# A change to a kernel

A Trainium2 kernel in Tile. Each change is traced through the code before it is run; then its result is given, and at the end why.

## The inputs

From the reference program:

~~~python
D_MODEL = 1024
BATCH = 1
SEQ = 256
DEPTH = 2
HEAD_DIM = 64
NSA_HEADS = 8
NSA_GROUPS = 2
CMP_BLOCK = 32
CMP_STRIDE = 16
CMP_HIDDEN = 256
SEL_BLOCK = 64
SEL_TOPK = 8
NSA_WINDOW = 512
SWA_HEADS = 8
SWA_GROUPS = 2
SWA_WINDOW = 128
FOX_HEADS = 8
FOX_GATE_BIAS = 3.0
Q_BLOCK = 128
REL_BUCKETS = 32
REL_MAX_DIST = 128
D_FF = 2816
N_BRANCH = 3
LN_EPS = 1e-5
DN_ALPHA = (2 * DEPTH) ** 0.25
DN_BETA = (8 * DEPTH) ** -0.25
W_A = NSA_HEADS * HEAD_DIM
KV_A = NSA_GROUPS * HEAD_DIM
W_B = SWA_HEADS * HEAD_DIM
KV_B = SWA_GROUPS * HEAD_DIM
W_C = FOX_HEADS * HEAD_DIM
D_IN = W_A + 6 * KV_A + 3 * NSA_HEADS + W_B + 2 * KV_B + 3 * W_C + FOX_HEADS
N_MIXERS = 2
SSD_D_INNER = 2 * D_MODEL
SSD_HEAD_DIM = 64
SSD_N_HEADS = SSD_D_INNER // SSD_HEAD_DIM
SSD_N_GROUPS = 4
SSD_HEADS_PER_GROUP = SSD_N_HEADS // SSD_N_GROUPS
SSD_D_STATE = 128
SSD_D_CONV = 4
SSD_CHUNK = 128
SSD_CONV_DIM = SSD_D_INNER + 2 * SSD_N_GROUPS * SSD_D_STATE
ATT_HEAD_DIM = 64
ROPE_THETA = 500000.0
def setup_inputs(seed=0):
    out = dict(first_inputs(seed))
    for name, value in second_inputs(seed + 1).items():
        if name != "x":
            out[name + "_2"] = value
    return out
def setup_inputs(seed=0):
    import zlib
    import numpy as np
    out = dict(_drawn_inputs(seed))
    spreads = {}
    factors = {'cmp_pe_k': 28.302,
     'cmp_pe_v': 5.167,
     'swa_sinks': 7.675,
     'fox_b_f': 39.64,
     'b_gate': 51.826,
     'ssd_conv_b_2': 3.151,
     'ssd_d_2': 30.103,
     'ssd_norm_w_2': 5.033,
     'moe_b_router_group_2': 18.366,
     'moe_b_router_expert_2': 6.492}
    for name, (base, spread) in spreads.items():
        noise = np.random.default_rng([zlib.crc32(name.encode()), seed]).standard_normal(out[name].shape)
        drawn = base * np.exp(spread * noise) if base else spread * noise
        out[name] = jnp.asarray(drawn.astype(out[name].dtype))
    for name, factor in factors.items():
        out[name] = (out[name] * factor).astype(out[name].dtype)
    return out
~~~

## The kernel

This version passes the check below. Parts that the changes do not touch are left out, as marked.

~~~python
import math
from contextlib import ExitStack, contextmanager
import numpy as np
import concourse.bass as bass
import concourse.tile as tile
from concourse import mybir
from concourse._compat import with_exitstack
F32 = mybir.dt.float32
F32R = mybir.dt.float32r
I32 = mybir.dt.int32
AF = mybir.ActivationFunctionType
ALU = mybir.AluOpType
AX = mybir.AxisListType
PSUM = bass.MemoryType.PSUM
D = 1024
# ... lines 16 to 22 stand in the diff
TAIL = 4
MTAIL = 4
SC2 = 2
DTAIL = 2
W2 = 4
F = 2816
DEPTH = 2
ALPHA = float((2 * DEPTH) ** 0.25)
LN_EPS = 1e-5
RMS_EPS = 1e-5
NEG = -1e30
TWO_PI = (6.28125, 0.0019350051879882812, 3.0199159819e-07)
PI_DOWN = 3.1415925
@with_exitstack
def tile_stack(ctx: ExitStack, tc: tile.TileContext, a: dict, out: bass.AP):
    nc = tc.nc
    def pool(name, bufs, space=bass.MemoryType.SB, side=None):
        return tc.tile_pool(name=name, bufs=bufs, space=space, side=side, reuse_waits="tile")
    const = ctx.enter_context(pool(name="const", bufs=1))
    wraw = ctx.enter_context(pool(name="wraw", bufs=NRAW))
    whl = ctx.enter_context(pool(name="whl", bufs=NSPLIT))
    xp = ctx.enter_context(pool(name="xp", bufs=1))
    def raw_tile(shape, name="w"):
        return wraw.tile(shape, F32, tag="w", name=name)
    behind = {}
    order = mybir.DependencyInfo(mybir.DependencyClass.NoSync, mybir.DependencyReason.DATA)
    def split_tile(shape):
        t = whl.tile([128, 2] + list(shape[1:]), F32R, tag="w8", name="whl")
        return t[:, 0], t[:, 1]
    def follow(x, *before):
        for y in before:
            if y is not None:
# ... lines 55 to 65 left out
    def split(w, shape):
        hi, lo = split_tile(shape)
        after_norm(nc.scalar.activation(out=hi, in_=w, func=AF.Copy),
                   nc.vector.tensor_tensor(out=lo, in0=w, in1=hi.bitcast(F32), op=ALU.subtract))
        return hi, lo
    def xh(c, t=None):
        return X["h"][:, :, c, :] if t is None else X["h"][:, t, c, :]
    def xl(c, t=None):
        return X["l"][:, :, c, :] if t is None else X["l"][:, t, c, :]
    def acc_half(accs, t, wh, wl, mh, ml, first, last):
        for hf in range(2):
            hs = slice(hf * 512, (hf + 1) * 512)
            mm3(accs[t][hf], mh[:, t * 128:(t + 1) * 128], ml[:, t * 128:(t + 1) * 128], wh[:, hs], wl[:, hs], first=first, last=last, skip=True)
    def acc_second(accs, c, n, wh, wl, mh, ml):
        for t in range(2):
            acc_half(accs, t, wh, wl, mh, ml, first=(c == 0), last=(c == n - 1))
    def acc_tiles(p, name, tags=None):
        return [[p.tile([128, 512], F32, tag=(tags or name) + str(2 * t + hf), name=f"{name}{2 * t + hf}") for hf in range(2)] for t in range(2)]
    def tail_half(accs, ks):
        def f(t):
            ts = slice(t * 128, (t + 1) * 128)
            for hf in range(2):
                hs = slice(hf * 512, (hf + 1) * 512)
                for n, (wh, wl, mh, ml) in enumerate(ks):
                    mm3(accs[t][hf], mh[:, ts], ml[:, ts], wh[:, hs], wl[:, hs], first=False, last=(n == len(ks) - 1), skip=True)
        return f
    def project_group(tiles, ws):
        for c in range(KC):
            for i, (wh, wl, n) in enumerate(ws):
                mm3(tiles[i // 2][0:n, i % 2, :], wh[:, c], wl[:, c], xh(c), xl(c),
                    first=(c == 0 and i % 2 == 0), last=(c == KC - 1), skip=True)
        return [tiles[i // 2][:, i % 2, :] for i in range(len(ws))]
    def load_cols(src, c0, n=256):
        t = raw_tile([128, KC, n])
        behind["load"] = nc.sync.dma_start(out=t, in_=src[:, c0:c0 + n].rearrange("(c p) m -> p c m", p=128))
        return t
    def load_rows(src, r0, n=2):
        t = raw_tile([128, n, D])
        nc.sync.dma_start(out=t, in_=src[r0 * 128:(r0 + n) * 128, :].rearrange("(c p) m -> p c m", p=128))
        return t
    def mm3(o, wh, wl, xh, xl, first, last, skip=False):
        nc.tensor.matmul(out=o, lhsT=wh, rhs=xh, start=first, stop=False, skip_group_check=skip)
        nc.tensor.matmul(out=o, lhsT=wh, rhs=xl, start=False, stop=False, skip_group_check=skip)
        return nc.tensor.matmul(out=o, lhsT=wl, rhs=xh, start=False, stop=last, skip_group_check=skip)
# ... lines 110 to 112 left out
    nc.vector.memset(ones, 1.0 / D)
# ... lines 114 to 121 left out
    def load_params(pp, pq):
        rows = []
        for name, pat in prow:
            ap = a[name].rearrange(pat, p=128)
            rows.append((name, ap, ap.shape[0]))
        base = 0
        stage = []
        for i in range(2):
            t = pp.tile([128, 128], F32, tag="prow", name=f"prow{i}")
            nc.vector.memset(t, 0.0)
            stage.append(t)
# ... lines 133 to 151 left out
    X = {}
    def x_tile(key, shape=(128, 2, KC, 128), dtype=F32R):
        return xp.tile(list(shape), dtype, tag="x" + key, name="x" + key)
    X["k"] = xp.tile([128, 2, D], F32, tag="xk", name="xk")
    def new_x():
        X["h"], X["l"] = x_tile("h"), x_tile("l")
    def turn_x(trp, t, hf, src, tag):
        ps = trp.tile([128, 4, 128], F32, tag=tag, name="xps")
        for c in range(4):
            nc.tensor.transpose(ps[:, c, :], src[:, c * 128:(c + 1) * 128], ident)
        cs = slice(hf * 4, hf * 4 + 4)
        return (nc.scalar.activation(out=X["h"][:, t, cs, :], in_=ps, func=AF.Copy),
                nc.vector.tensor_tensor(out=X["l"][:, t, cs, :], in0=ps, in1=X["h"][:, t, cs, :].bitcast(F32), op=ALU.subtract))
    last_tanh = []
    def tanh(out, in_, **kw):
        last_tanh[:-3] = []
        last_tanh.append(nc.scalar.activation(out=out, in_=in_, func=AF.Tanh, **kw))
# ... lines 169 to 172 left out
    def warm(out, n, after):
        for _ in range(n):
            x = nc.tensor.matmul(out=out, lhsT=ones, rhs=ones.unsqueeze(1).to_broadcast([128, 2, 128]), start=True, stop=True,
                                 skip_group_check=True)
            tc.add_manual_dep(x.ins, after.ins.name, order, reason="clock")
    def spread(ap):
        return ap.unsqueeze(0).to_broadcast([128, ap.shape[0]])
    def by_rows(ap):
        return ap.rearrange("p (k f) -> p f k", k=4)
    def finish(accs, last, scale, g, b, trp, tag="tr", room=None, dealt=False, was_dealt=False, write=None, loaded=False, before=(None, None)):
        behind["act0"], behind["dve0"] = before
        with pool(name="lnt", bufs=2) as tmp, ExitStack() as own:
            if room is not None:
                room = own.enter_context(pool(name="lnr", bufs=1, side=room))
                gb = room.tile([128, 2, D], F32, name="gb")
                r = room.tile([128, 2, D], F32, name="lnx")
            else:
                gb = raw_tile([128, 2, D], "gb")
                r = X["k"]
            for i, p in enumerate((g, b)):
# ... lines 193 to 197 left out
            if write is None:
# ... lines 199 to 207 left out
            def summed(t, hf):
                hs = slice(hf * 512, (hf + 1) * 512)
                k, z = X["k"][:, t, hs], r[:, t, hs]
                if was_dealt:
                    dve(V.scalar_tensor_tensor(out=flat(z), in0=by_rows(k), scalar=ALPHA * scale, in1=flat(accs[t][hf]), op0=ALU.mult, op1=ALU.add))
                else:
                    dve(V.scalar_tensor_tensor(out=z, in0=k, scalar=ALPHA * scale, in1=accs[t][hf], op0=ALU.mult, op1=ALU.add))
                dve(V.bn_stats(out=sm[t][0][:, hf * 6:hf * 6 + 6], in_=z))
            def centred(t):
# ... lines 217 to 223 left out
                for hf in range(2):
                    hs = slice(hf * 512, (hf + 1) * 512)
                    dve(V.scalar_tensor_tensor(out=r[:, t, hs], in0=r[:, t, hs], scalar=mv[:, 0:1], in1=gb[:, 0, hs], op0=ALU.subtract, op1=ALU.mult))
# ... lines 227 to 229 left out
            def scaled(t, hf):
                hs = slice(hf * 512, (hf + 1) * 512)
                y, bias, rs = r[:, t, hs], gb[:, 1, hs], sm[t][2]
                k = y if write is not None else X["k"][:, t, hs]
# ... lines 234 to 237 left out
                if write is not None:
# ... lines 239 to 246 left out
            if write is None:
# ... lines 248 to 252 left out
            if write is None:
# ... lines 254 to 262 left out
    def ffn(w1, w2, g, b, setup=None):
        NG = F // 256
        with pool(name="accps", bufs=1, space=PSUM) as aps, pool(name="gups", bufs=1, space=PSUM) as gps, \
                pool(name="trps", bufs=2, space=PSUM) as trp, pool(name="ffnt", bufs=2) as tmp:
            if setup is not None:
                setup = setup(trp)
            raw, hs, marked = {}, {}, []
            def load(G):
                for q in range(2):
                    t = raw_tile([128, 4, 2, 256])
                    for i in range(2):
                        c0 = i * F + G * 256
                        nc.sync.dma_start(out=t[:, :, i, :], in_=w1[q * 512:(q + 1) * 512, c0:c0 + 256].rearrange("(c p) m -> p c m", p=128))
                    raw[G, q] = t
                raw[G, 2] = load_rows(w2, 2 * G)
            def gate_up(G):
# ... lines 279 to 282 left out
                ws = []
                for k in range(0, KC, 2):
                    w = raw[G, k // 4][:, k % 4:k % 4 + 2].rearrange("p c i m -> p c (i m)")
                    hi, lo = split(w, [128, 2, 512])
                    ws += [(hi[:, i, :], lo[:, i, :]) for i in range(2)]
                turns = [(k, t) for t in range(2) for k in range(KC)] if G == 0 else [(k, t) for k in range(KC) for t in range(2)]
                for k, t in turns:
                    mm3(gu[:, t, :], xh(k, t), xl(k, t), *ws[k], first=(k == 0), last=(k == KC - 1), skip=True)
# ... lines 291 to 297 left out
            def turned(G, e):
                ps = trp.tile([128, 2, S], F32, tag="tr", name="hT")
# ... lines 300 to 303 left out
                hl = tmp.tile([128, 2, S], F32R, tag="hlo", name="hlo", bufs=3)
# ... lines 305 to 308 left out
            def down(G):
                hh, hl = hs.pop(G)
                return [split(raw[G, 2][:, j, :], [128, D]) + (hh[:, j, :], hl[:, j, :]) for j in range(2)]
            load(0)
            for G in range(NG):
# ... lines 314 to 324 left out
                if G == 1:
                    two = [aps.tile([128, 2, 512], F32, tag=f"acc{t}", name=f"acc{t}") for t in range(2)]
                    accs = [[a_[:, hf, :] for hf in range(2)] for a_ in two]
# ... lines 328 to 369 left out
    def setup_mix(pp, pq):
# ... lines 371 to 397 left out
        ps = pq.tile([16, TW], F32, tag="tr", name="ptr")
# ... lines 399 to 405 left out
        ts = [bias_tile(pp, h, nc.gpsimd, 8) for h in range(8)]
# ... lines 407 to 411 left out
    def token_mix(l):
        w_in, w_gate, w_out = a["w_in"][l], a["w_gate"][l], a["w_out"][l]
        with ExitStack() as st:
# ... lines 415 to 420 left out
            pop = st2.enter_context(pool(name="pop", bufs=2, space=PSUM))
            def load(src, c0, n=256):
                t = raw_tile([128, KC, n])
                nc.sync.dma_start(out=t, in_=src[:, c0:c0 + n].rearrange("(c p) m -> p c m", p=128))
                return t
# ... lines 426 to 468 left out
            def branch_gate(r):
                gt = ap_.tile([128, 2, D], F32, tag="gt", name="gt", bufs=1)
                for hf in range(2):
# ... lines 472 to 474 left out
                    ws = []
# ... lines 476 to 489 left out
            def branch_out(r, w, pair, oh, ol, gt, done=None):
                for q in range(2):
                    t = raw_tile([128, 4, 512])
                    cs = slice(q * 512, q * 512 + 512)
# ... lines 494 to 498 left out
                    ws = []
# ... lines 500 to 503 left out
                    for i in range(2):
                        ts = slice(i * 128, (i + 1) * 128)
# ... lines 506 to 515 left out
            gt = branch_gate(0)
            t = load(w_in, 512)
            ws = []
# ... lines 519 to 523 left out
            for n, ps in enumerate(project_group([pps.tile([128, 2, S], F32, tag="pp", name="pp") for _ in range(2)], ws)):
# ... lines 525 to 531 left out
            def compress_load(i, nm):
                w1 = a[f"cmp_{nm}_w1"][l].rearrange("(h i d) m -> h d i m", h=2, d=64)
                ts = []
# ... lines 535 to 542 left out
            def compress(i, ts):
                hp4 = scp.tile([128, 256], F32, tag="sc", name="hid4")
                for k in range(16):
                    o = k % 4 * 32
                    nc.tensor.matmul(out=hp4[o:o + 32], lhsT=blk[:, i, k, :], rhs=ts[k // 8][:, k % 8, :], start=(k < 4), stop=(k >= 12),
                                     skip_group_check=True, tile_position=(0, o))
# ... lines 549 to 562 left out
                hT = wk.tile([128, 2, 2, 4, 32], F32, tag="hidT", name="hidT", bufs=1)
# ... lines 564 to 568 left out
            ts, w2 = compress_load(0, "k")
            hT = compress(0, ts)
# ... lines 571 to 589 left out
            ts, w2 = compress_load(1, "v")
            hT = compress(1, ts)
# ... lines 592 to 623 left out
                s = wk.tile([128, 2, 4, 32], F32, tag="cs", name="cs", bufs=1)
# ... lines 625 to 719 left out
            gt = branch_gate(1)
# ... lines 721 to 753 left out
            gt = branch_gate(2)
# ... lines 755 to 757 left out
            accs = acc_tiles(acp, "macc")
            mh = [ap_.tile([128, 4, S], F32R, tag=k, name="mh", bufs=n) for k, n in (("q", 2), ("ka", 1))]
            ml = [ap_.tile([128, 4, S], F32R, tag=k, name="ml", bufs=n) for k, n in (("q", 2), ("kb", 1))]
            def done(q, t):
# ... lines 762 to 764 left out
                ts = slice(t * 128, (t + 1) * 128)
# ... lines 766 to 777 left out
    DI, HS, GS = 2048, 32, 4
# ... lines 779 to 795 left out
        ps = pp.tile([128, S], F32, tag="pp", name="pp")
# ... lines 797 to 808 left out
    def ssd(g, b):
        w_in, w_out = a["ssd_w_in_2"][0], a["ssd_w_out_2"][0]
        with ExitStack() as st:
# ... lines 812 to 832 left out
            ts = [load_cols(w_in, DI + 2048 + i * 256) for i in range(2)]
            early = [acp.tile([128, 2, S], F32, tag=f"sacc{i}", name="early") for i in range(2)]
            for c, ps in enumerate(project_group(early, [cols(t, k * 128) for t in ts for k in range(2)])):
                conv(ps, 16 + c, bc[:, 0, c, :])
            t = raw_tile([128, KC, 32])
# ... lines 838 to 850 left out
            nc.vector.tensor_tensor(out=da, in0=dt, in1=arow.unsqueeze(1).to_broadcast([128, 2, HS]), op=ALU.mult)
# ... lines 852 to 855 left out
            nc.tensor.matmul(out=ps, lhsT=da[:, 0, :], rhs=tri, start=True, stop=False, skip_group_check=True)
            nc.tensor.matmul(out=ps[:, 128:256], lhsT=da[:, 1, :], rhs=tri[:, 0:128], start=False, stop=True, skip_group_check=True)
# ... lines 858 to 860 left out
            cs = big.tile([128, 2, HS], F32, name="cs")
# ... lines 862 to 865 left out
            nc.vector.tensor_copy(out=cs, in_=ps)
# ... lines 867 to 881 left out
            def mix(j, xs, csb, y):
                e = wk.tile([128, 2, 384], F32, tag="e", name="e")
                for k in range(2):
                    h = 2 * j + k
                    nc.scalar.activation(out=e[:, k, 0:256], in_=csb[:, h % 4, :], func=AF.Relu, bias=cs[:, 0, h:h + 1], scale=-1.0)
                    nc.scalar.activation(out=e[:, k, 256:384], in_=csb[:, h % 4, 128:256], func=AF.Relu, bias=cs[:, 1, h:h + 1], scale=-1.0)
                nc.scalar.activation(out=e, in_=e, func=AF.Exp, scale=-1.0)
                nc.vector.tensor_tensor(out=e, in0=e, in1=cbm[:, j // 4, :].unsqueeze(1).to_broadcast([128, 2, 384]), op=ALU.mult)
# ... lines 890 to 893 left out
                nc.vector.tensor_tensor(out=xr, in0=pt.rearrange("p i (h d) -> p i h d", h=2),
                                        in1=dth[:, :, 2 * j:2 * j + 2].unsqueeze(3).to_broadcast([128, 2, 2, 64]), op=ALU.mult)
                yp = yps.tile([128, S], F32, tag="y", name="yp")
                for part in range(2):
                    for k in range(2):
                        o = yp[k * 64:k * 64 + 64]
                        if part == 0:
                            nc.tensor.matmul(out=o, lhsT=xr[:, 0, k, :], rhs=e[:, k, 0:256], start=True, stop=False, skip_group_check=True)
                        else:
                            nc.tensor.matmul(out=o[:, 128:256], lhsT=xr[:, 1, k, :], rhs=e[:, k, 256:384], start=False, stop=True,
                                             skip_group_check=True)
                nc.vector.scalar_tensor_tensor(out=y, in0=xs, scalar=dcol[:, j:j + 1], in1=yp, op0=ALU.mult, op1=ALU.add)
            accs = acc_tiles(acp, "sacc")
            parts = {}
            rows = {}
            def normed(k, y):
# ... lines 910 to 914 left out
                ms = late.tile([128, S], F32, tag="ms", name="ms", bufs=1)
                nc.vector.tensor_scalar(out=ms, in0=ps, scalar1=2.0, scalar2=None, op0=ALU.mult)
                rs = rsqrt_tile(late, ms, eps_r)
                for j in range(4):
                    nc.vector.scalar_tensor_tensor(out=y[:, j, :], in0=y[:, j, :], scalar=col("ssd_norm_w_2", 4 * k + j), in1=rs,
                                                   op0=ALU.mult, op1=ALU.mult)
                    yh = late.tile([128, S], F32R, tag="yh", name="yh", bufs=5 + TAIL)
                    yl = late.tile([128, S], F32R, tag="yl", name="yl", bufs=5 + TAIL)
                    nc.scalar.activation(out=yh, in_=y[:, j, :], func=AF.Copy)
                    nc.vector.tensor_tensor(out=yl, in0=y[:, j, :], in1=yh.bitcast(F32), op=ALU.subtract)
                    parts[4 * k + j] = (yh, yl)
            def out_w(j):
                if j % 2 == 0:
                    rows[0] = load_rows(w_out, j)
                return split(rows[0][:, j % 2, :], [128, D]) + parts.pop(j)
            for k in range(GS):
                y = late.tile([128, 4, S], F32, tag="yg", name="yg")
                for i in range(2):
                    csb = wk.tile([128, 4, S], F32, tag="csb", name="csb")
                    p = 2 * k + i
                    nc.scalar.dma_start(out=csb, in_=csd[4 * p:4 * p + 4, :].unsqueeze(0).to_broadcast([128, 4, S]))
                    tx = load_cols(w_in, DI + p * 256)
                    if p == 4:
                        behind["early"] = behind["load"]
                    tz = load_cols(w_in, p * 256)
                    for c in range(2):
# ... lines 941 to 950 left out
                        if 0 < k < 3:
                            acc_second(accs, j - 4, 16, *out_w(j - 4))
# ... lines 953 to 955 left out
            for j in range(8, 16 - TAIL):
                acc_second(accs, j, 16, *out_w(j))
# ... lines 958 to 961 left out
            finish(accs, tail_half(accs, tail), 1.0, g, b, trp, room="left", dealt=True, loaded=True)
    def dilated(g_, b_):
        wq, wo = a["attn_w_qkv_2"][0], a["attn_w_o_2"][0]
        with ExitStack() as st:
# ... lines 966 to 974 left out
            pop = st2.enter_context(pool(name="pop", bufs=1, space=PSUM))
# ... lines 976 to 982 left out
            nc.scalar.dma_start(out=pi, in_=a["positions_2"].to_broadcast([128, S]))
# ... lines 984 to 988 left out
            nc.vector.tensor_scalar(out=kk, in0=kk, scalar1=12582912.0, scalar2=None, op0=ALU.subtract)
# ... lines 990 to 1004 left out
            def load128(c0):
                t = raw_tile([128, KC, 128])
                behind["load"] = nc.sync.dma_start(out=t, in_=wq[:, c0:c0 + 128].rearrange("(c p) m -> p c m", p=128))
                return t
            def rope(ps, scale, dst=None, kz=None):
                f = wk.tile([128, S], F32, tag="rf", name="rf")
                nc.scalar.activation(out=f, in_=ps, func=AF.Copy, scale=scale)
# ... lines 1012 to 1016 left out
                if dst is not None:
                    nc.vector.tensor_tensor(out=dst, in0=f, in1=t, op=ALU.add)
                else:
                    for k in range(2):
                        pr = slice(k * 64, k * 64 + 64)
                        nc.vector.tensor_tensor(out=kz[pr, k, :], in0=f[pr], in1=t[pr], op=ALU.add)
            kzs = []
            for i in range(6):
# ... lines 1025 to 1027 left out
                kzs.append(kz)
            def heads(j):
                qs, ks, vs = [], [], []
                for p in range(3):
                    c0 = p * 1536 + j * 128
                    if j == 2 and p == 0:
                        behind["early"] = behind["load"]
# ... lines 1035 to 1040 left out
                    nc.scalar.activation(out=f, in_=ps, func=AF.Copy)
# ... lines 1042 to 1046 left out
                    qs.append(q)
                    ks.append(kz)
                    vs.append(v)
                return qs, ks, vs
            def attention(j, qs, ks, vs, scp, ptp, pop):
                pts = []
                for k in range(2):
                    m = wk.tile([128, 16], F32, tag="m", name="m")
                    ss = []
                    for p in range(3):
# ... lines 1057 to 1060 left out
                        for i, (sl, bs) in enumerate(((slice(0, 128), masks[:, p, 128:256]), (slice(128, 384), masks[:, p, :]))):
# ... lines 1062 to 1064 left out
                        ss.append(s)
                    for p in range(3):
                        for i, sl in enumerate((slice(0, 128), slice(128, 384))):
# ... lines 1068 to 1073 left out
                    for p in range(3):
                        for i, sl in enumerate((slice(0, 128), slice(128, 384))):
# ... lines 1076 to 1080 left out
                        nc.scalar.activation(out=pT, in_=pt, func=AF.Copy)
                        js.append(pT)
                    pts.append(js)
                po = pop.tile([128, S], F32, tag="po", name="po")
                for p in range(3):
                    for part in range(2):
                        for k in range(2):
                            o = po[k * 64:k * 64 + 64]
                            v = vs[p][:, part, k * 64:k * 64 + 64]
                            if part == 0:
                                nc.tensor.matmul(out=o, lhsT=v, rhs=pts[k][p][:, 0:256], start=(p == 0), stop=False, skip_group_check=True)
                            else:
                                nc.tensor.matmul(out=o[:, 128:256], lhsT=v, rhs=pts[k][p][:, 256:384], start=False, stop=(p == 2),
                                                 skip_group_check=True)
                nc.scalar.activation(out=oh[:, j, :], in_=po, func=AF.Copy)
                nc.vector.tensor_tensor(out=ol[:, j, :], in0=po, in1=oh[:, j, :].bitcast(F32), op=ALU.subtract)
            for j in range(3):
                attention(j, *heads(j), scp, ptp, pop)
# ... lines 1099 to 1101 left out
            acp = st.enter_context(pool(name="dacc", bufs=1, space=PSUM))
            accs = acc_tiles(acp, "dacc")
            with pool(name="scp2", bufs=SC2, space=PSUM) as scp, pool(name="ptp2", bufs=3 - SC2, space=PSUM) as ptp, \
                    pool(name="pop2", bufs=1, space=PSUM) as pop:
                rows = {}
                def out_w(j):
                    if j % 2 == 0:
                        rows[0] = load_rows(wo, j)
                    return split(rows[0][:, j % 2, :], [128, D]) + (oh[:, j, :], ol[:, j, :])
                attention(3, *parts, scp, ptp, pop)
                for j in range(4 - DTAIL):
                    acc_second(accs, j, 4, *out_w(j))
                ops = [out_w(j) for j in range(4 - DTAIL, 4)]
            st3.close()
# ... lines 1116 to 1122 stand in the diff
    rb = const.tile([128, DEPTH, 36], F32, name="rb")
    def setup_moe():
        nc.gpsimd.dma_start(out=iota, in_=a["c_iota"])
        for l in range(DEPTH):
            for h in range(2):
                nc.gpsimd.dma_start(out=rw[:, l, h * 4:h * 4 + 4, 0:4], in_=a["moe_w_router_group_2"][l][h * 512:(h + 1) * 512, :].rearrange("(p k) m -> p k m", k=4))
                nc.gpsimd.dma_start(out=rw[:, l, h * 4:h * 4 + 4, 4:36], in_=a["moe_w_router_expert_2"][l][h * 512:(h + 1) * 512, :].rearrange("(p k) m -> p k m", k=4))
            nc.gpsimd.dma_start(out=rb[:, l, 0:4], in_=spread(a["moe_b_router_group_2"][l]))
            nc.gpsimd.dma_start(out=rb[:, l, 4:36], in_=spread(a["moe_b_router_expert_2"][l]))
        yield
    def router_parts(rp, l):
        rs = rp.tile([128, KC, 72], F32R, name="rs")
        follow(nc.scalar.activation(out=rs[:, :, 0:36], in_=rw[:, l], func=AF.Copy), behind["act"])
        follow(nc.vector.tensor_tensor(out=rs[:, :, 36:72], in0=rw[:, l], in1=rs[:, :, 0:36].bitcast(F32), op=ALU.subtract), behind["dve"])
        return rs
    def moe(l, g_, b_, rs, write=False):
        w_g, w_u, w_d = a["moe_w_gate_2"][l], a["moe_w_up_2"][l], a["moe_w_down_2"][l]
        with ExitStack() as st:
            acp = st.enter_context(pool(name="eacc", bufs=1, space=PSUM))
            accs = acc_tiles(acp, "eacc")
# ... lines 1143 to 1145 left out
            mp = st3.enter_context(pool(name="em", bufs=2, space=PSUM))
            st4 = st.enter_context(ExitStack())
            ahead = [st4.enter_context(pool(name=f"ahead{i}", bufs=1)) for i in range(AHEAD)]
            gup = st4.enter_context(pool(name="egu", bufs=1, space=PSUM))
            def T(shape, name, dtype=F32):
                return rt.tile(shape, dtype, name=name)
            turn = [-1]
            slots = [(s[0], int(s[1:] or 0)) for s in ORDER[l].split()]
            pt = mp.tile([128, 2, 72], F32, tag="m", name="lgp")
            for t in range(2):
                for c in range(KC):
                    nc.tensor.matmul(out=pt[:, t, :], lhsT=xh(c, t), rhs=rs[:, c, :], start=(c == 0 and t == 0), stop=False, skip_group_check=True)
                    nc.tensor.matmul(out=pt[:, t, 0:36], lhsT=xl(c, t), rhs=rs[:, c, 0:36], start=False, stop=(c == KC - 1 and t == 1), skip_group_check=True)
# ... lines 1159 to 1161 left out
            nc.vector.tensor_tensor(out=lo, in0=pt[:, :, 36:72], in1=rb[:, l, :].unsqueeze(1).to_broadcast([128, 2, 36]), op=ALU.add)
# ... lines 1163 to 1169 left out
                nc.vector.tensor_copy(out=f, in_=ix)
                return v, f
            gv, gi = top(lg[:, :, 0:8], "g")
            far = T([128, 2, 4], "far")
            for i in range(2):
                nc.vector.tensor_scalar(out=far[:, i, :], in0=iota[:, 0:4], scalar1=gi[:, i, 0:1], scalar2=-3.0e38,
                                        op0=ALU.not_equal, op1=ALU.mult)
            lm = T([128, 2, NE], "lm")
            nc.vector.tensor_tensor(out=lm.rearrange("p i (g j) -> p i g j", g=4), in0=lg[:, :, 8:40].rearrange("p i (g j) -> p i g j", g=4),
                                    in1=far.unsqueeze(3).to_broadcast([128, 2, 4, 8]), op=ALU.add)
            ev, ei = top(lm, "e")
            mk = T([128, 2, NE], "mk")
            for i in range(2):
# ... lines 1183 to 1189 stand in the diff
            nc.tensor.matmul(out=ps[:, 1, :], lhsT=tri[:, 0:128], rhs=mk[:, 1, :], start=True, stop=False)
            nc.tensor.matmul(out=ps[:, 1, :], lhsT=allones, rhs=mk[:, 0, :], start=False, stop=True)
            nc.tensor.matmul(out=ps[:, 2, :], lhsT=allones, rhs=mk[:, 0, :], start=True, stop=False)
            x = nc.tensor.matmul(out=ps[:, 2, :], lhsT=allones, rhs=mk[:, 1, :], start=False, stop=True)
            warm(gup.tile([128, HID], F32, tag="u", name="idle")[:, 0:256], W2, x)
            rk = T([128, 2, NE], "rk")
            nc.vector.tensor_tensor(out=rk, in0=ps[:, 0:2, :], in1=mk, op=ALU.mult)
            nc.vector.tensor_scalar(out=rk, in0=rk, scalar1=-1.0, scalar2=None, op0=ALU.add)
            gt = T([128, 2, NE], "gt")
            def weights():
                ge = T([128, 2, 4], "ge")
                nc.vector.tensor_tensor(out=ge, in0=lg[:, :, 0:4], in1=gv[:, :, 0:1].to_broadcast([128, 2, 4]), op=ALU.subtract)
                nc.scalar.activation(out=ge, in_=ge, func=AF.Exp)
                gw = T([128, 2], "gw")
                nc.vector.reduce_sum(out=gw, in_=ge, axis=AX.X)
                nc.vector.reciprocal(out=gw, in_=gw)
                w2 = T([128, 2, 2], "w2")
                nc.vector.tensor_tensor(out=w2, in0=ev[:, :, 0:2], in1=ev[:, :, 0:1].to_broadcast([128, 2, 2]), op=ALU.subtract)
                nc.scalar.activation(out=w2, in_=w2, func=AF.Exp)
                wsum = T([128, 2], "wsum")
                nc.vector.reduce_sum(out=wsum, in_=w2, axis=AX.X)
                nc.vector.reciprocal(out=wsum, in_=wsum)
                nc.vector.tensor_tensor(out=wsum, in0=wsum, in1=gw, op=ALU.mult)
                nc.vector.tensor_tensor(out=w2, in0=w2, in1=wsum.unsqueeze(2).to_broadcast([128, 2, 2]), op=ALU.mult)
                g1 = T([128, 2, NE], "g1")
                for i in range(2):
                    for k, g in enumerate((gt, g1)):
                        nc.vector.tensor_scalar(out=g[:, i, :], in0=iota[:, 0:NE], scalar1=ei[:, i, k:k + 1], scalar2=w2[:, i, k:k + 1],
                                                op0=ALU.is_equal, op1=ALU.mult)
                nc.vector.tensor_tensor(out=gt, in0=gt, in1=g1, op=ALU.add)
# ... lines 1220 to 1223 left out
            gtb = T([128, 2, 8], "gtb")
            def beyond():
                nov = T([128, NE], "nov")
                fst = T([128, NE], "fst")
                nc.vector.tensor_scalar(out=nov, in0=cnt, scalar1=float(CAP), scalar2=None, op0=ALU.is_gt)
                for k in (2, 3):
                    nc.vector.scalar_tensor_tensor(out=nov, in0=cnt, scalar=float(k * CAP), in1=nov, op0=ALU.is_gt, op1=ALU.add)
# ... lines 1231 to 1233 left out
                nc.vector.tensor_tensor(out=fst, in0=fst, in1=nov, op=ALU.subtract)
# ... lines 1235 to 1237 left out
                ibv = iota[:, 0:NOV].unsqueeze(2).to_broadcast(bs)
                nc.vector.tensor_tensor(out=s2, in0=ibv, in1=fst.unsqueeze(1).to_broadcast(bs), op=ALU.subtract)
                nc.vector.tensor_scalar(out=sel, in0=s2, scalar1=0.0, scalar2=None, op0=ALU.is_ge)
                lt2 = T([128, NOV, NE], "lt2")
                nc.vector.tensor_tensor(out=lt2, in0=s2, in1=nov.unsqueeze(1).to_broadcast(bs), op=ALU.is_lt)
                nc.vector.tensor_tensor(out=sel, in0=sel, in1=lt2, op=ALU.mult)
                nc.vector.tensor_scalar(out=s2, in0=s2, scalar1=float(CAP), scalar2=float(CAP), op0=ALU.mult, op1=ALU.add)
                nc.vector.tensor_tensor(out=s2, in0=s2, in1=sel, op=ALU.mult)
                base = T([128, NOV], "base")
                nc.vector.reduce_sum(out=base, in_=s2, axis=AX.X)
                nc.vector.tensor_tensor(out=lt2, in0=sel, in1=iota[:, 0:NE].unsqueeze(1).to_broadcast(bs), op=ALU.mult)
                nc.vector.reduce_sum(out=fb[:, 0:NOV], in_=lt2, axis=AX.X)
                nc.vector.tensor_copy(out=ib, in_=fb[0:1, :])
                nc.vector.memset(rkb, 0.0)
                nc.vector.memset(gtb, 0.0)
                for i in range(2):
                    for src, dst in ((rk, rkb), (gt, gtb)):
                        nc.vector.tensor_tensor(out=lt2, in0=sel, in1=src[:, i, :].unsqueeze(1).to_broadcast(bs), op=ALU.mult)
                        nc.vector.reduce_sum(out=dst[:, i, 0:NOV], in_=lt2, axis=AX.X)
                    nc.vector.tensor_tensor(out=rkb[:, i, 0:NOV], in0=rkb[:, i, 0:NOV], in1=base, op=ALU.subtract)
            done = {}
            def first_copy(k):
                return nc.vector.tensor_copy if k == 0 else (lambda out, in_: nc.scalar.activation(out=out, in_=in_, func=AF.Copy))
            def phase(*ins):
                for x in ins:
                    if done.get("pe") is not None:
# ... lines 1264 to 1287 stand in the diff
                for h in range(2):
                    for w, o in ((wg, gps), (wu, ups)):
                        for c in range(4):
                            for e in range(n):
                                ms.append(nc.tensor.matmul(
                                    out=o[e * CAP:(e + 1) * CAP], lhsT=xg[:, h * 4 + c, e * CAP:(e + 1) * CAP],
                                    rhs=w[e][h][:, c, :], start=(h + c == 0), stop=(h == 1 and c == 3), skip_group_check=True))
                phase(*ms)
# ... lines 1296 to 1303 stand in the diff
                phase(*[nc.tensor.transpose(ht[:, c, 0:P], t[0:P, c // 2 * 256 + c % 2:(c // 2 + 1) * 256:2], ident[0:P, 0:P])
# ... lines 1305 to 1312 stand in the diff
                    for hf, yp in enumerate(yps):
                        for c in (c0, c0 + 1):
                            for e in range(n):
                                ms.append(nc.tensor.matmul(out=yp[e * CAP:(e + 1) * CAP], lhsT=hT[:, c, e * CAP:(e + 1) * CAP],
# ... lines 1317 to 1330 stand in the diff
            def next_tile(shape):
                turn[0] += 1
                kind, i = slots[turn[0] % len(slots)]
                if kind == "r":
                    return raw_tile(shape)
                if kind == "s":
# ... lines 1337 to 1343 stand in the diff
                    wg.append([]), wu.append([]), wd.append([])
                for h in range(2):
                    for k, dst in ((0, wg), (1, wu)):
                        for e, w in enumerate(ws):
                            t = next_tile([128, 4, HID])
                            x = nc.sync.dma_start(out=t, in_=w[k][h * 512:(h + 1) * 512, :].rearrange("(p c) m -> p c m", p=128))
                            if turn[0] < len(slots) and "early" in behind:
                                tc.add_manual_dep(x.ins, behind["early"].ins.name, order, reason="the weights at hand first")
                            dst[e].append(t)
                for h in range(2):
                    for e, w in enumerate(ws):
                        t = next_tile([128, 2, D])
# ... lines 1356 to 1379 stand in the diff
                    with tc.For_i(0, total, 1) as b:
                        ex = nc.sync.value_load(ib[0:1, bass.ds(b, 1)], min_val=0, max_val=NE - 1)
# ... lines 1382 to 1391 stand in the diff
                        done["pe"] = None
                        for f in gather(os, CAP, xg):
                            f()
# ... lines 1395 to 1424 stand in the diff
            finish(accs, combine, 1.0, g_, b_, mp, tag="m", room="left", was_dealt=True, write=out if write else None, before=(done["t"], done["hT"]))
    with pool(name="inps", bufs=4, space=PSUM) as ips:
        new_x()
        table("exp_and_others")
        for t in range(2):
            nc.sync.dma_start(out=X["k"][:, t, :], in_=a["x"][0, t * 128:(t + 1) * 128, :])
        for t in range(2):
            for hf in range(2):
                turn_x(ips, t, hf, X["k"][:, t, hf * 512:(hf + 1) * 512], "tr")
    def setup_all(ips):
        with pool(name="setp", bufs=2) as inp:
            parts = [load_params(inp, ips), setup_mix(inp, ips), setup_ssd(), setup_moe()]
            for k in range(3):
# ... lines 1438 to 1489 left out
def kernel(**inputs):
# ... lines 1491 to 1494 left out
    for name, arr in list((n, inputs[n]) for n in _INS) + list(constants().items()):
        arr = np.ascontiguousarray(arr)
        arrays[f"in_{name}_dram"] = arr
        aps[name] = nc.dram_tensor(f"in_{name}_dram", arr.shape, mybir.dt.from_np(arr.dtype), kind="ExternalInput").ap()
    o = nc.dram_tensor("out_0_dram", (S, D), mybir.dt.from_np(np.dtype("float32")), kind="ExternalOutput").ap()
# ... lines 1500 to 1502 left out
    return np.asarray(r.results[0]["out_0_dram"]).reshape(1, S, D)
~~~

## The check

Each version is built for the chip and then run in the instruction-level simulator with its race detector on. The run must end, and the outputs must be finite and agree with the reference within bounds. A version can fail by a data race, a semaphore race, a deadlock, NaN or inf, wrong values, a read of memory that it has not written, or a refusal by the build. The simulator fills memory that was never written with NaN and refuses most reads of bytes that still belong to an earlier tile. Tile gives a tile its slot at its first write; tiles of one tag take their slots in the order in which the code first writes them, while other ready work may be reordered; a deadlock over slots is found when the kernel is built.

## Change 1, to the kernel above

~~~diff
--- before.py
+++ after.py
@@ -16,7 +16,7 @@
 S = 256
 KC = D // 128
 NRAW = 4
-ORDER = ("a6 r r r r a5 a4 a3 s s s s s s s s a2 a1 a0 x0 x1", "a6 a5 r r r r a4 a3 a2 a1 a0 s s s s s s s s x0 x1")
+ORDER = ("a4 r r r r a3 a2 a1 s s s s s s s s a0", "a4 a3 r r r r a2 a1 a0 s s s s s s s s")
 SETUPG = (2, 5, 8)
 NSPLIT = 8
 AT_HAND = 4
@@ -1116,7 +1116,7 @@
             trp = st.enter_context(pool(name="dtrp", bufs=2, space=PSUM))
             finish(accs, tail_half(accs, ops), 1.0, g_, b_, trp, room="left", dealt=True)
     NE, CAP, HID, NOV = 32, 64, 512, 7
-    AHEAD = 7
+    AHEAD = 5
     U32 = mybir.dt.uint32
     iota = const.tile([128, 64], F32, name="iota")
     rw = const.tile([128, DEPTH, KC, 36], F32, name="rw")
@@ -1183,7 +1183,10 @@
                 a0 = wk.tile([128, NE], F32, tag="a0", name="a0")
                 nc.vector.tensor_scalar(out=a0, in0=iota[:, 0:NE], scalar1=ei[:, i, 0:1], scalar2=None, op0=ALU.is_equal)
                 nc.vector.scalar_tensor_tensor(out=mk[:, i, :], in0=iota[:, 0:NE], scalar=ei[:, i, 1:2], in1=a0, op0=ALU.is_equal, op1=ALU.add)
-            xt = X["k"]
+            xt = [x_tile(k, (128, 2, D)) for k in "hl"]
+            for i in range(2):
+                nc.scalar.activation(out=xt[0][:, i, :], in_=X["k"][:, i, :], func=AF.Copy)
+                nc.gpsimd.tensor_tensor(out=xt[1][:, i, :], in0=X["k"][:, i, :], in1=xt[0][:, i, :].bitcast(F32), op=ALU.subtract)
             ps = mp.tile([128, 3, NE], F32, tag="m", name="rkp")
             allones = tri[:, 128:256]
             nc.tensor.matmul(out=ps[:, 0, :], lhsT=tri[:, 0:128], rhs=mk[:, 0, :], start=True, stop=True)
@@ -1264,24 +1267,29 @@
                         tc.add_manual_dep(x.ins, done["pe"].ins.name, order, reason="phase")
                 done["pe"] = ins[-1]
             def gather(os, P, xg):
-                def half(q):
-                    ps = mp.tile([128, 4, 128], F32, tag="m", name="xgp")
+                def step(q):
+                    ps = mp.tile([128, 2, 256], F32, tag="m", name="xgp")
                     ms = []
-                    for c in range(4):
+                    for c in range(2):
+                        cs = slice((q * 2 + c) * 128, (q * 2 + c + 1) * 128)
                         for i in range(2):
-                            ms.append(nc.tensor.matmul(out=ps[:, c, 0:P], lhsT=xt[:, i, (q * 4 + c) * 128:(q * 4 + c + 1) * 128], rhs=os[i],
-                                                       start=(i == 0), stop=(i == 1)))
+                            for k in range(2):
+                                ms.append(nc.tensor.matmul(out=ps[:, c, 0:P], lhsT=xt[k][:, i, cs], rhs=os[i], start=(i + k == 0), stop=(i + k == 2)))
                     phase(*ms)
-                    first_copy(1 - q)(out=xg[:, q * 4:q * 4 + 4, 0:P], in_=ps[:, :, 0:P])
-                return [lambda q=q: half(q) for q in range(2)]
-            def run(xg, ogs, loads, n, then=()):
+                    first_copy(1 - q % 2)(out=xg[:, q * 2:q * 2 + 2, 0:P], in_=ps[:, :, 0:P])
+                return [lambda q=q: step(q) for q in range(4)]
+            def run(xg, ogs, loads, n, then=((), ())):
                 P = n * CAP
                 wg, wu, wd = loads
-                then = list(then)
                 ogp = mp.tile([128, S], F32, tag="m", name="ogp")
                 phase(*[nc.tensor.transpose(ogp[0:P, i * 128:(i + 1) * 128], ogs[i], ident) for i in range(2)])
-                og = wk.tile([128, S], F32, tag="og", name="og", bufs=1)
+                og = wk.tile([128, S], F32R, tag="og", name="og")
+                ogl = wk.tile([128, S], F32R, tag="ogl", name="ogl")
+                if P < 128:
+                    for x in (og, ogl):
+                        nc.gpsimd.memset(x[P:128].bitcast(F32), 0.0)
                 nc.scalar.activation(out=og[0:P], in_=ogp[0:P], func=AF.Copy, scale=0.5)
+                nc.vector.scalar_tensor_tensor(out=ogl[0:P], in0=ogp[0:P], scalar=0.5, in1=og[0:P].bitcast(F32), op0=ALU.mult, op1=ALU.subtract)
                 gps = gup.tile([128, HID], F32, tag="g", name="gps")
                 ups = gup.tile([128, HID], F32, tag="u", name="ups")
                 ms = []
@@ -1296,8 +1304,8 @@
                 t = wk.tile([128, HID], F32, tag="t", name="t", bufs=1)
                 tanh(out=t[0:P], in_=gps[0:P], scale=0.5)
                 done["t"] = last_tanh[-1]
-                if then:
-                    then.pop(0)()
+                for f in then[0]:
+                    f()
                 nc.vector.scalar_tensor_tensor(out=t[0:P], in0=t[0:P], scalar=1.0, in1=gps[0:P], op0=ALU.add, op1=ALU.mult)
                 nc.vector.tensor_tensor(out=t[0:P], in0=t[0:P], in1=ups[0:P], op=ALU.mult)
                 ht = mp.tile([128, 4, 128], F32, tag="m", name="htp")
@@ -1305,8 +1313,8 @@
                         for c in range(4)])
                 hT = wk.tile([128, 4, 128], F32, tag="hT", name="hT", bufs=1)
                 done["hT"] = nc.vector.tensor_copy(out=hT[:, :, 0:P], in_=ht[:, :, 0:P])
-                if then:
-                    then.pop(0)()
+                for f in then[1]:
+                    f()
                 yps = [mp.tile([128, 512], F32, tag="m", name="yp") for hf in range(2)]
                 ms = []
                 for c0 in range(0, 4, 2):
@@ -1317,14 +1325,16 @@
                                                            rhs=wd[e][c // 2][:, c % 2, hf * 512:(hf + 1) * 512], start=(c == 0), stop=(c == 3),
                                                            skip_group_check=True))
                 phase(*ms)
-                ys = [wk.tile([128, 512], F32, tag=k, name="y", bufs=1) for k in ("t", "hT")]
+                yh, yl = ([wk.tile([128, 512], F32R, tag=f"{k}{hf}", name=k, bufs=1) for hf in range(2)] for k in ("yh", "yl"))
                 for hf, yp in enumerate(yps):
-                    nc.scalar.activation(out=ys[hf][0:P], in_=yp[0:P], func=AF.Copy)
+                    nc.scalar.activation(out=yh[hf][0:P], in_=yp[0:P], func=AF.Copy)
+                    nc.vector.tensor_tensor(out=yl[hf][0:P], in0=yp[0:P], in1=yh[hf][0:P].bitcast(F32), op=ALU.subtract)
                 first = not done.get("sum")
                 done["sum"] = True
                 def combine(t):
-                    return [nc.tensor.matmul(out=accs[t][hf], lhsT=og[0:P, t * 128:(t + 1) * 128], rhs=ys[hf][0:P], start=first, stop=True,
-                                             skip_group_check=True) for hf in range(2)]
+                    ts = slice(t * 128, (t + 1) * 128)
+                    return [nc.tensor.matmul(out=accs[t][hf], lhsT=w[:, ts], rhs=y[hf], start=(first and n == 0), stop=(n == 2), skip_group_check=True)
+                            for hf in range(2) for n, (w, y) in enumerate(((og, yh), (og, yl), (ogl, yh)))]
                 return combine
             def add(combine):
                 phase(*combine(0), *combine(1))
@@ -1337,7 +1347,7 @@
                     return whl.tile(shape, F32, tag="w8", name="whl")
                 if kind == "a":
                     return ahead[i].tile(shape, F32, tag="a", name="wa")
-                return x_tile("hl"[i], shape, F32)
+                raise ValueError(kind)
             def load(ws):
                 wg, wu, wd = [], [], []
                 for e in ws:
@@ -1356,24 +1366,25 @@
                         nc.sync.dma_start(out=t, in_=w[2][h * 256:(h + 1) * 256, :].rearrange("(p c) m -> p c m", p=128))
                         wd[e].append(t)
                 return wg, wu, wd
-            def places(q):
+            def places(d):
                 os = []
                 for i in range(2):
-                    o = wk.tile([128, 2, CAP], F32, tag=f"ot{i}", name="ot")
-                    nc.vector.tensor_tensor(out=o, in0=iota[:, 0:CAP].unsqueeze(1).to_broadcast([128, 2, CAP]),
-                                            in1=rk[:, i, 2 * q:2 * q + 2].unsqueeze(2).to_broadcast([128, 2, CAP]), op=ALU.is_equal)
+                    o = wk.tile([128, 4, CAP], F32R, tag=f"ot{i}", name="ot")
+                    nc.vector.tensor_tensor(out=o, in0=iota[:, 0:CAP].unsqueeze(1).to_broadcast([128, 4, CAP]),
+                                            in1=rk[:, i, 4 * d:4 * d + 4].unsqueeze(2).to_broadcast([128, 4, CAP]), op=ALU.is_equal)
                     os.append(o)
                 return os
             def weighted(q, os):
                 ogs = []
                 for i, o in enumerate(os):
                     og = wk.tile([128, 2, CAP], F32, tag=f"ogt{i}", name="ogt", bufs=1)
-                    nc.vector.tensor_tensor(out=og, in0=o, in1=gt[:, i, 2 * q:2 * q + 2].unsqueeze(2).to_broadcast([128, 2, CAP]), op=ALU.mult)
+                    nc.vector.tensor_tensor(out=og, in0=o[:, q % 2 * 2:q % 2 * 2 + 2, :].bitcast(F32),
+                                            in1=gt[:, i, 2 * q:2 * q + 2].unsqueeze(2).to_broadcast([128, 2, CAP]), op=ALU.mult)
                     ogs.append(og.rearrange("p e s -> p (e s)"))
                 return ogs
-            def gather_pair(os):
-                xg = wk.tile([128, KC, 128], F32, tag="xg", name="xg", bufs=1)
-                return xg, gather([o.rearrange("p e s -> p (e s)") for o in os], 2 * CAP, xg)
+            def gather_four(os):
+                xg = wk.tile([128, KC, 256], F32, tag="xg", name="xg", bufs=1)
+                return xg, gather([o.rearrange("p e s -> p (e s)") for o in os], 4 * CAP, xg)
             def more():
                 total = nc.values_load(ib[0:1, 7:8], min_val=0, max_val=NOV)
                 with tc.If(total > 0):
@@ -1382,10 +1393,10 @@
                         ld = load([tuple(w[bass.ds(ex, 1)].rearrange("o r m -> (o r) m") for w in (w_g, w_u, w_d))])
                         os, ogs = [], []
                         for i in range(2):
-                            o = wk.tile([128, CAP], F32, tag=f"ot{i}", name="ov")
+                            o = wk.tile([128, CAP], F32R, tag=f"ot{i}", name="ov")
                             og = wk.tile([128, CAP], F32, tag=f"ogt{i}", name="ogv", bufs=1)
                             nc.vector.tensor_scalar(out=o, in0=iota[:, 0:CAP], scalar1=rkb[:, i, bass.ds(b, 1)], scalar2=None, op0=ALU.is_equal)
-                            nc.vector.tensor_scalar(out=og, in0=o, scalar1=gtb[:, i, bass.ds(b, 1)], scalar2=None, op0=ALU.mult)
+                            nc.vector.tensor_scalar(out=og, in0=o.bitcast(F32), scalar1=gtb[:, i, bass.ds(b, 1)], scalar2=None, op0=ALU.mult)
                             os.append(o)
                             ogs.append(og)
                         xg = next_tile([128, KC, 256])
@@ -1395,30 +1406,37 @@
                         add(run(xg, ogs, ld, 1))
                         done["pe"] = None
             NP = NE // 2
+            combine = None
             for q in range(NP):
                 ld = load([(w_g[e], w_u[e], w_d[e]) for e in (2 * q, 2 * q + 1)])
                 if q == 0:
                     os = places(0)
                     weights()
-                    xg, steps = gather_pair(os)
+                    xg, steps = gather_four(os)
                     for f in steps:
                         f()
                 if q == NP - 1:
+                    add(combine)
+                    combine = None
                     more()
                 ogs = weighted(q, os)
-                steps = ()
-                if q < NP - 1:
-                    os = places(q + 1)
-                    hold = {}
-                    def first_half(os=os, hold=hold):
-                        hold["xg"], hold["steps"] = gather_pair(os)
-                        hold["steps"][0]()
-                    steps = (first_half, lambda hold=hold: hold["steps"][1]())
-                combine = run(xg, ogs, ld, 2, steps)
-                if q < NP - 1:
-                    add(combine)
-                if q < NP - 1:
-                    xg = hold["xg"]
+                one, two = [], []
+                if q % 2 == 1 and q < NP - 1:
+                    os = places(q // 2 + 1)
+                    hold = []
+                    def start(os=os, hold=hold):
+                        hold[:] = gather_four(os)
+                        hold[1][0]()
+                    one += [start, lambda hold=hold: hold[1][1]()]
+                    two += [lambda hold=hold: hold[1][2]()]
+                if combine is not None:
+                    one.append(lambda f=combine: phase(*f(0)))
+                    two.append(lambda f=combine: phase(*f(1)))
+                if q % 2 == 1 and q < NP - 1:
+                    two.append(lambda hold=hold: hold[1][3]())
+                combine = run(xg[:, :, q % 2 * 128:], ogs, ld, 2, (one, two))
+                if q % 2 == 1 and q < NP - 1:
+                    xg = hold[0]
                 if q == 1:
                     beyond()
             st4.close()
~~~

### Trace

1. Hunks in order.
 - `ORDER`: 21 entries become 17 per layer (x0, x1, a5, a6 go). `AHEAD` goes from 7 to 5.
 - `xt`: was `X["k"]`, becomes two F32R tiles under tags `xh` and `xl`, written by ScalarE and GpSimd.
 - `gather`: four steps of `[128, 2, 256]` PSUM, with hi and lo passes.
 - `run`: `og`, `ogl`, `yh`, `yl` are F32R; `then` is a pair of lists; `combine` is three products over 128 rows.
 - `next_tile`: the x kind now raises.
 - `places`, `gather_four`: work on four experts; `weighted` slices two of the four.
 - `more`: `ov` is F32R.
 - Main loop: combine is deferred by one trip, and finished before `more()` at q = 15.

2. `xt` and its slots. `x_tile(k, (128, 2, D))` has 8 KiB per partition, the size of `X["h"]`, with one buffer per tag. Does a later reader of `X["h"]` block it? The printed readers in `moe` are the router matmuls `xh(c, t)` and `xl(c, t)`, issued before. GpSimd reads SBUF only: `X["k"]` and `xt[0]`, both SBUF. This closes.

3. Gather flags. For each c the order is (i,k) = (0,0), (0,1), (1,0), (1,1), with `start=(i + k == 0)` true once and `stop=(i + k == 2)` true once. For c=1 the start clears the bank's bits, but c=0's sum is already complete and its data stays, as the Trainium skill's PSUM page says of `first_mm`. The tile is 2×256×4 = 2048 bytes, one bank. Steps 0 to 3 write `xg` columns 0..7.

4. Slices of `xg`. At q=0, `xg[:, :, 0:]` has experts 0 and 1 at columns 0..127. At q=1, `128:` gives experts 2 and 3. At q=1 `start` allocates the next `xg` in one buffer; the old tile's last readers, the gate matmuls of that same run, are issued before `for f in then[0]`. At q=13, `places(7)` covers `rk` 28..31, used at q=14 and 15. Correct.

5. Deferred combine. `yh`/`yl` have one buffer each. The combine of q-1 is issued in `then[0]` (half 0) and `then[1]` (half 1), both ahead of the run's `yh` writes. `og` drops the explicit `bufs=1`, so two generations overlap under the pool's default; the default stands in lines left out. At q=15 `add(combine)` precedes `more()`, and `combine = None` empties it. `start=(first and n == 0)` holds only for q=0, where each `accs[t][hf]` is its own bank.

6. Partial rows in `more`. There P = 64: `og` and `ogl` get `memset(x[P:128]...)`, but `yh[hf]` is written only in `[0:P]`, while `combine` reads `rhs=y[hf]` on all 128 partitions. Rows 64..127 hold bytes of the q=14 tile. The zeros in `og` protect the value, not the read: the simulator refuses bytes that belong to an earlier tile. This is met only at run time and only if `total > 0`, which depends on routing counts not shown.

7. Weight slots. Is the shorter `ORDER` enough around `more()`? A pair's `load` takes 2×2×2 = 8 gate/up tiles plus 2×2 = 4 down tiles, 12 in all. In `more`, one expert takes 4 + 2 = 6, then `xg = next_tile([128, KC, 256])` takes a seventh. At q=15, `ld = load(...)` is issued at the top of the trip, then `more()`, then `run(...)` reads `ld`. So 12 tiles stay live across the block, and 7 more are asked for: 19. Before the change there were 21 slots; now 17.

8. The positions for layer 0. Loads 0..14 take turns 0..179, and q=15 takes 180..191. Modulo 17: 180 gives 10, so q=15 uses entries 10..16 and 0..4. Entries are 0: a4, 1..4: r, 5: a3, 6: a2, 7: a1, 8..15: s, 16: a0. So q=15 holds six of the eight `w8` slots (`NSPLIT = 8`). `more` uses turns 192..198, entries 5..11: a3, a2, a1 for wg h0, wu h0, wg h1; s for wu h1, wd 0, wd 1 and `xg`. That is four s tiles with two free slots.

9. Can the third s tile, wd 1, be freed a slot in time?
 - The six older tiles are released by gate, up and down matmuls of `run` for q=15, which the code issues after `more()`, outside the `If`; instructions in an `If` block are not interleaved with those outside.
 - wu h1 is released by up matmuls, which need `xg`; `xg` shares tag `w8` and is first written after wd 1, so it waits behind it.
 - wd 0 is released by down matmuls, later still.

 So wd 1 waits on something that waits on wd 1, or on a run placed after the block. No printed line resets `turn` or changes the kind.

10. Layer 1 cross-check. Entries are a4, a3, four r at 2..5, a2, a1, a0 at 6..8, s at 9..16. q=15 on 10..16 and 0..4 holds seven s; `more` on 5..11 wants s at 9, 10 and 11: three with one free. Same cycle. In the old order, q=15 starts at 180 mod 21 = 12 and `more` runs at 3..9: s use is 4 + 2 of eight and r use is 2 + 2 of four, so it fitted.

11. Could a loop that never runs avoid this? The slot is assigned when the kernel is built, whatever `total` is at run time, since the block is traced once.

12. Space: `AHEAD` frees 2×8 KiB = 16 KiB; the four `yh`/`yl` tiles add 8 KiB and `xg` 4 KiB, and `og`, `ogl` and `ot` add about 5 KiB if the hidden `wk` default is 2. The total cannot be formed from the printed lines.

13. Weighing: the slot cycle around `more()` is certain on every schedule and is met at the build, before any run. The stale rows of `yh` come second and need an overflowing expert. The forecast is a deadlock over the `w8` slots found when the kernel is built.

Verdict before the run: it deadlocks (chance of passing: 4 in 100).

### Result

The version deadlocked.

~~~text
DeadlockException: Deadlock detected!
Tile whl_16261 (needed by I-16233, BassTileConditionalBlock from kernel.py::1390) is waiting for a slot of tag 'w8' of pool 'whl' (bufs=8); only 6 of that tag's slots are held (by whl_16183, whl_16185, whl_16187, whl_16189, whl_16191, whl_16193), but this control-flow block can't start until as many are free as its body uses.
Tile w_16645 (needed by I-16646, InstDMACopy from kernel.py::1007) is waiting for a slot of tag 'w' (without tag= or offset=, a tile's tag is its name) of pool 'wraw' (bufs=4); all of that tag's slots are held by w_16199, w_16201, w_16203, w_16205.
If the tiles on a line above must be live at the same time, raise bufs= for their tag or give some of them another tag.
  line 1518, in kernel: with tile.TileContext(nc) as tc:
~~~

## Trying a fix

Steps 7 to 9 already found it. `whl_16261` needs `w8` for the conditional block; `whl_16183` to `whl_16193` are the six of eight held by the last pair's load, and the body wants four. The `w_16645` line is a later load behind `w_16199` to `w_16205`, that same pair. Nineteen live tiles exceed 17 slots, so the load has to follow `more()`. Step 6's partial `yh` and `yl` are mended too.

~~~diff
--- before.py
+++ after.py
@@ -1327,4 +1327,7 @@
                 phase(*ms)
                 yh, yl = ([wk.tile([128, 512], F32R, tag=f"{k}{hf}", name=k, bufs=1) for hf in range(2)] for k in ("yh", "yl"))
+                if P < 128:
+                    for x in yh + yl:
+                        nc.gpsimd.memset(x[P:128].bitcast(F32), 0.0)
                 for hf, yp in enumerate(yps):
                     nc.scalar.activation(out=yh[hf][0:P], in_=yp[0:P], func=AF.Copy)
@@ -1409,4 +1412,8 @@
             combine = None
             for q in range(NP):
+                if q == NP - 1:
+                    add(combine)
+                    combine = None
+                    more()
                 ld = load([(w_g[e], w_u[e], w_d[e]) for e in (2 * q, 2 * q + 1)])
                 if q == 0:
@@ -1416,8 +1423,4 @@
                     for f in steps:
                         f()
-                if q == NP - 1:
-                    add(combine)
-                    combine = None
-                    more()
                 ogs = weighted(q, os)
                 one, two = [], []
~~~

The block now takes turns 180 to 186, entries 10 to 16: six `w8` slots and `a0` in layer 0, seven `w8` slots in layer 1, all within eight and released by the run of q = 14. The last pair then uses entries 0 to 11. All 128 rows that `combine` reads are written. The remaining risks are the hidden depth of `wk`, its space, and numerical or ordering faults that the deadlock hid; they seem smaller than the chance of passing. Chance of passing: 83 in 100.

The patched version passed the check.

The run confirms that the patch cures the deadlock for the check; it was not run on a chip. One claim overreaches: "so the load has to follow `more()`". The sum of 19 against 17 does show that some tag runs short, since `ORDER` names each slot once, but not that the whole load must move. By the printed code the four down loads alone could follow: `more()` would take entries 1 to 7, with no `s` in either layer. The patch places the last pair's loads behind the block in code order. No run tested the `memset` alone, and nothing printed shows whether `total` is above 0 in the check, so the pass need not have exercised it.

## Why change 1 failed

The rule comes from the message: a block "can't start until as many are free as its body uses". It counts each tag by itself, so tiles that only a later `run` reads must leave room for the whole body. The old 21-entry `ORDER[0]` did: q = 15 on 12..20 and 0..2 and `more()` on 3..9 made four plus two `s` and two plus two `r`.

On a chip. The build stops while the instructions are being ordered, so no program exists and nothing reaches a chip.

The trace in hindsight. Steps 7 and 8 decided it; their counts, six `s` held and four wanted, fit the message.

Step 9 is false at "The six older tiles are released by gate, up and down matmuls": the six are turns 180..185, all gate or up tiles, while the down tiles sit in `r`. Its "wd 1 waits on something that waits on wd 1" is also false: nothing in the body starts, since the block needs all four slots free first. Its other branch, "a run placed after the block", is the cause. Step 10's "Same cycle" is false for the same reason, though its three wanted against one free is right.

Step 4 is false in a detail that changes nothing: the last readers of the old `xg` in `run` are the up matmuls, not the gate matmuls. Both are issued before `for f in then[0]`.

Step 10's old-order counts stand under layer 1 but are layer 0's: the old `ORDER[1]` gives seven plus zero `s` and one plus three `r`, which fits as well.

Step 11's doubt is settled: the build refuses whatever `total` is.

Step 6's second fault was never shown by a run, since the build stopped first; the patched version removes it by zeroing rows 64..127 of `yh` and `yl`. Steps 5 and 12 leaned on the unprinted `wk` default.

To carry over. When a rotation of tile slots is shortened, recount at each control-flow block how many slots of each tag are held by tiles read after it, and how many of the tag's slots the whole body takes for tiles that it first writes: the block needs that many free before it starts. Here moving the last pair's loads behind the block left the body its `w8` slots.
